# A change to a kernel

A Trainium2 kernel in Tile for eight cores. Each change is traced through the code before it is run; then its result is given, and at the end why.

## The inputs

From the reference program:

~~~python
D_MODEL = 2048
BATCH = 1
SEQ = 256
DEPTH = 1
PLE_DIM = 256
MIX_W = D_MODEL
HGRN_W = MIX_W // 2
CONV_W = MIX_W - HGRN_W
HGRN_HEAD_DIM = 128
HGRN_HEADS = HGRN_W // HGRN_HEAD_DIM
HGRN_CHUNK = 64
CONV_K = 3
CONV_GROUPS = 8
D_FF = 5632
EPS = 1e-6
MIX_IN = 4 * HGRN_W + 3 * CONV_W
SPLITS = [HGRN_W, 2 * HGRN_W, 3 * HGRN_W, 4 * HGRN_W,
          4 * HGRN_W + CONV_W, 4 * HGRN_W + 2 * CONV_W]
kernel_name = "hymba_hgrn2_shortconv_macaron"
_first_inputs = setup_float32
_narrow_inputs = setup_float32
~~~

The reference program's inputs, by name, type and shape, before any split over the cores:

~~~text
x: bfloat16 [1, 256, 2048]
p: bfloat16 [1, 1, 256, 256]
norm_ffn1: bfloat16 [1, 2048]
ffn1_gate: bfloat16 [1, 2048, 5632]
ffn1_up: bfloat16 [1, 2048, 5632]
ffn1_down: bfloat16 [1, 5632, 2048]
norm_mix: bfloat16 [1, 2048]
w_in: bfloat16 [1, 2048, 7168]
conv_w: bfloat16 [1, 3, 1024]
hgrn_lb_logits: bfloat16 [2, 1024]
hgrn_norm: bfloat16 [1, 128]
conv_norm: bfloat16 [1, 1024]
w_out: bfloat16 [1, 2048, 2048]
norm_ffn2: bfloat16 [1, 2048]
ffn2_gate: bfloat16 [1, 2048, 5632]
ffn2_up: bfloat16 [1, 2048, 5632]
ffn2_down: bfloat16 [1, 5632, 2048]
norm_ple: bfloat16 [1, 2048]
w_ple: bfloat16 [1, 256, 2048]
w_ple_gate: bfloat16 [1, 2048, 2048]
norm_final: bfloat16 [2048]
~~~

## The kernel

This version passes the check below.

~~~python
import concourse.bass as bass
from concourse import mybir
BF = mybir.dt.bfloat16
F32 = mybir.dt.float32
F32R = mybir.dt.float32r
ACT = mybir.ActivationFunctionType
OP = mybir.AluOpType
AX = mybir.AxisListType
ENG = mybir.EngineType
ALL = ("core_a", "core_b", "hbm")
GROUPS = [list(range(8))]
D = 2048
EPS = 1e-6
LN_MIN = -44.0
def input_shard_spec():
    return {
        "ffn1_gate": (None, None, ALL),
        "ffn1_up": (None, None, ALL),
        "ffn1_down": (None, ALL, None),
        "ffn2_gate": (None, None, ALL),
        "ffn2_up": (None, None, ALL),
        "ffn2_down": (None, None, ALL),
        "norm_mix": (None, ALL),
        "norm_ffn2": (None, ALL),
        "norm_ple": (None, ALL),
        "norm_final": (ALL,),
        "conv_w": (None, None, ALL),
        "hgrn_lb_logits": (None, ALL),
        "conv_norm": (None, ALL),
        "w_out": (None, None, ALL),
        "w_ple": (None, None, ALL),
        "w_ple_gate": (None, None, ALL),
    }
def kernel(tc, ins, outs):
    nc = tc.nc
    with tc.sbuf_pool(name="sb", bufs=1) as sb, tc.psum_pool(name="ps", bufs=6) as ps:
        with tc.manual_schedule(engines={ENG.PE, ENG.SP, ENG.Activation, ENG.DVE, ENG.Pool}):
            build(tc, nc, ins, outs, sb, ps)
def build(tc, nc, ins, outs, sb, ps):
    def st(shape, dt=BF, name="t"):
        return sb.tile(shape, dt, name=name, tag=name, bufs=1)
    RV = [[st([128, 8, 128], BF, f"RV{h}{i}") for i in range(2)] for h in range(2)]
    U = [[st([128, 8, 128], BF, f"U{h}{i}") for i in range(2)] for h in range(2)]
    SSR = [[st([128, 8, 2 if n == 3 else 1], F32, f"SSR{n}_{h}") for h in range(2)] for n in range(4)]
    AC = [[st([128, 8, 128], BF, f"AC{h}{j}") for j in range(6)] for h in range(2)]
    shared = [t[:] for t in U[0] + U[1] + RV[0] + RV[1] + AC[0] + AC[1]] + [t[:] for n in SSR for t in n]
    with tc.collective(replica_groups=GROUPS, shared_outs=shared, sems=44) as cc:
        body(tc, nc, ins, outs, sb, ps, cc, RV, U, SSR, AC)
def body(tc, nc, ins, outs, sb, ps, cc, RV, U, SSR, AC):
    V, A, P, T = nc.vector, nc.scalar, nc.gpsimd, nc.tensor
    def bank(dt=F32, tag="bk"):
        return ps.tile([128, 512 if dt == F32 else 1024], dt, tag=tag, name=tag, bufs=6 if tag == "bk" else 2)
    def st(shape, dt=BF, name="t", tag=None, bufs=1):
        return sb.tile(shape, dt, name=name, tag=tag or name, bufs=bufs)
    dmas = []
    throttle = [0]
    def wload(out, in_):
        i = nc.sync.dma_start(out=out, in_=in_)
        if throttle[0]:
            tc.add_manual_dep(
                i.ins, dmas[-throttle[0]].ins.name,
                mybir.DependencyInfo(mybir.DependencyClass.Sync, mybir.DependencyReason.DATA),
                reason="queue depth",
            )
        dmas.append(i)
        return i
    def rowdma(out, in_):
        nc.scalar.dma_start(out=out, in_=in_)
    x = ins["x"][0]
    xv = x.rearrange("(h t) c -> t h c", h=2)
    xall = st([128, 2, 2048], BF, "xall", tag="S")
    xt = [xall[:, :, 512 * q:512 * q + 512] for q in range(4)]
    rows1 = st([16, 128], BF, "rows1")
    rowdma(rows1[:], ins["norm_ffn1"][0].rearrange("(k p) -> k p", p=128))
    rows = st([16, 128], BF, "rows")
    V.memset(rows[:], 0.0)
    lbl = st([2, 128], BF, "lbl")
    pt = st([128, 2, 256], BF, "pt")
    wple = st([128, 2, 256], BF, "wple")
    gfin = st([128, 256], BF, "gfin")
    gsrc = [ins["ffn1_gate"][0], ins["ffn2_gate"][0]]
    usrc = [ins["ffn1_up"][0], ins["ffn2_up"][0]]
    dsrc = [ins["ffn1_down"][0], ins["ffn2_down"][0]]
    kviews = [lambda a: a.rearrange("(k p) f -> p k f", p=128),
              lambda a: a.rearrange("(r i p) f -> p i r f", i=2, p=128)]
    def wsl(f, a, kk, n0, n1, c0, c1):
        if f == 0:
            return kviews[0](a)[:, 4 * kk + n0:4 * kk + n1, c0:c1]
        i, q = divmod(kk, 2)
        return kviews[1](a)[:, i, 4 * q + n0:4 * q + n1, c0:c1]
    W = [{}, {}]
    def load_g1(f, kk, mid=None):
        for m, src in ((0, gsrc[f]), (1, usrc[f])):
            W[f][m, kk] = st([128, 4, 384], BF, f"w{m}_{kk}")
        for n0, n1 in ((0, 2), (2, 4)) if f or mid else ((0, 4),):
            for m, src in ((0, gsrc[f]), (1, usrc[f])):
                wload(W[f][m, kk][:, n0:n1], wsl(f, src, kk, n0, n1, 0, 384))
            if mid and n0 == 0:
                wload(xt[mid], xv[:, :, 512 * mid:512 * mid + 512])
    def load_g2(f, kk):
        t = st([128, 4, 640], BF, f"w2_{kk}")
        for n0, n1 in ((0, 2), (2, 4)) if f else ((0, 4),):
            wload(t[:, n0:n1, 0:320], wsl(f, gsrc[f], kk, n0, n1, 384, 704))
            wload(t[:, n0:n1, 320:640], wsl(f, usrc[f], kk, n0, n1, 384, 704))
        W[f][2, kk] = t
    def load_down(f):
        Wd = []
        for j in range(6):
            n = 128 if j < 5 else 64
            t = st([128, D], BF, f"wd{j}") if j < 5 else wd5
            for c in range(2):
                o = t[0:n, 1024 * c:1024 * c + 1024]
                if f == 0:
                    wload(o, dsrc[0][128 * j:128 * j + n, 1024 * c:1024 * c + 1024])
                    small()
                elif j == 5:
                    wload(t[64 * c:64 * c + 64, 0:1024].rearrange("p (m c) -> p m c", m=4),
                          dsrc[1].rearrange("(m e k) c -> e k m c", e=2, k=704)[c, 640:704])
                else:
                    wload(o.rearrange("p (r c) -> p r c", r=4),
                          dsrc[1].rearrange("(r k) c -> k r c", r=8)[128 * j:128 * j + n, 4 * c:4 * c + 4])
            Wd.append(t)
        return Wd
    wd5 = st([128, D], BF, "wd5")
    def kmap(f, k):
        if f == 0:
            return divmod(k, 4)
        r, i = divmod(k, 2)
        return 2 * i + r // 4, r % 4
    def lhs(f, j, m, k):
        kk, r = kmap(f, k)
        if j < 3:
            return W[f][m, kk][:, r, 128 * j:128 * j + 128]
        c = 256 if j == 5 else (j - 3) * 128 + 384 * m
        return W[f][2, kk][:, r, c:c + 128]
    ones_bf = st([128, 128], BF, "ones_bf")
    V.memset(ones_bf[:], 1.0)
    mtab = st([128, 1], F32, "mtab")
    mhalf = st([128, 1], F32, "mhalf")
    V.memset(mhalf[:], -0.5)
    epst = st([128, 1], F32, "epst")
    V.memset(epst[:], EPS)
    tiny = st([128, 1], F32, "tiny")
    V.memset(tiny[:], 1e-30)
    ident = st([128, 128], BF, "ident")
    P.affine_select(ident[:], ones_bf[:], [[-1, 128]], OP.is_equal, 0.0, base=0, channel_multiplier=1)
    P.memset(wd5[64:128, :], 0.0)
    A.activation(mtab[:], mhalf[:], ACT.Silu)
    identf = st([128, 128], F32, "identf")
    V.tensor_copy(identf[:], ident[:])
    identr = st([128, 128], F32R, "identr")
    V.tensor_copy(identr[:], ident[:])
    wload(xt[0][:, :, 0:256], xv[:, :, 0:256])
    wload(xt[0][:, :, 256:512], xv[:, :, 256:512])
    for kk in range(3):
        load_g1(0, kk, kk + 1)
    load_g1(0, 3)
    load_g2(0, 0)
    load_g2(0, 1)
    pid = nc.sync.partition_id()
    load_g2(0, 2)
    smalls = [(rows[o:e, :], src) for o, e, src in (
        (0, 2, ins["norm_mix"][0].rearrange("(k p) -> k p", p=128)),
        (2, 4, ins["norm_ffn2"][0].rearrange("(k p) -> k p", p=128)),
        (4, 6, ins["norm_ple"][0].rearrange("(k p) -> k p", p=128)),
        (6, 9, ins["conv_w"][0]), (9, 10, ins["hgrn_norm"][:, :]), (10, 11, ins["conv_norm"][:, :]))]
    smalls.append((lbl[:], ins["hgrn_lb_logits"][:, :]))
    def small():
        if smalls:
            wload(*smalls.pop(0))
    load_g2(0, 3)
    Wd1 = load_down(0)
    def rstd_pre(ssum, n, name, c=1.0):
        ms = st([128, 1], F32, name + "_ms")
        V.tensor_scalar(ms[:], ssum, c / n, c * EPS, op0=OP.mult, op1=OP.add)
        return ms
    def rstd_pow(ms, name, dt=F32):
        r = st([128, 1], dt, name + "_r")
        P.tensor_tensor(r[:], ms[:], mhalf[:], op=OP.pow)
        return r
    def bcast(out, r, copy=None):
        b = bank(tag="t")
        T.matmul(b[:, 0:128], r[:].to_broadcast([128, 128]), identr[:], start=True, stop=True)
        if copy is V:
            V.tensor_copy(out, b[:, 0:128])
        else:
            A.copy(out, b[:, 0:128])
    def warm(n):
        b = bank()
        for _ in range(n):
            T.matmul(b[:, 0:128], ones_bf[:], ones_bf[:], start=True, stop=True)
    warm(18)
    gains1 = st([128, 16], F32, "gains1")
    gb = bank(BF, tag="t")
    T.transpose(gb[:, 0:16], rows1[:], ident[0:16, 0:16])
    V.tensor_copy(gains1[:], gb[:, 0:16])
    u1t = st([128, 16, 256], BF, "u1t")
    ssx = st([128, 2, 4], F32, "ssx")
    def xtr(kp):
        b = bank(BF, tag="t")
        for q in range(2):
            k = 2 * kp + q
            for h in range(2):
                T.transpose(b[:, q * 256 + h * 128:q * 256 + h * 128 + 128],
                            xt[k // 4][:, h, 128 * (k % 4):128 * (k % 4) + 128], ident[:])
        k = 2 * kp
        V.tensor_scalar(u1t[:, k, :], b[:, 0:256], gains1[:, k:k + 1], None, op0=OP.mult)
        A.mul(u1t[:, k + 1, :], b[:, 256:512], gains1[:, k + 1:k + 2])
    def xsq(q):
        for h in range(2):
            junk = st([128, 512], BF, "junk")
            A.activation(junk[:], xt[q][:, h, :], ACT.Square, accum_out=ssx[:, h, q:q + 1])
    acts = [[st([128, 128], BF, f"act{h}_{j}") for j in range(6)]
            for h in range(2)]
    for h in range(2):
        P.memset(acts[h][5][64:128, :], 0.0)
    def outs_of(hs):
        return [(h, 0 if len(hs) == 1 else 128 * h) for h in hs]
    ffn2 = [False]
    def gmul(b, R, n, p0=0, p1=128, name="gt"):
        g = st([p1 - p0, n], BF, name, bufs=2)
        V.tensor_tensor(g[:], b[p0:p1, 0:n], R[p0:p1], op=OP.mult)
        s = st([p1 - p0, n], BF, name + "s", bufs=2)
        A.activation(s[:], g[:], ACT.Silu)
        return s
    def ev(hs, j, s, u):
        p = 64 if j == 5 else 128
        for h, o in outs_of(hs):
            V.tensor_tensor(acts[h][j][0:p], s[0:p, o:o + 128], u[0:p, o:o + 128], op=OP.mult)
            if ffn2[0]:
                if j == 5:
                    V.tensor_tensor(acts[h][5][64:128], s[0:64, o:o + 128], u[0:64, o:o + 128], op=OP.mult)
                ag(AC[h][j][:], acts[h][j][:])
    def evac1(hs, j, b, R, n):
        s = gmul(b, R, n)
        u = st([128, n], BF, "ut", bufs=2)
        V.tensor_tensor(u[:], b[:, n:2 * n], R, op=OP.mult)
        ev(hs, j, s, u)
    def evac2(hs, bb, R, n):
        b5 = bb[5]
        s5 = gmul(b5, R, n, 0, 64, "g5")
        u3 = st([128, n], BF, "ut", bufs=2)
        V.tensor_tensor(u3[0:64], b5[64:128, 0:n], R[64:128], op=OP.mult)
        yield
        b3 = bb[3]
        s3 = gmul(b3, R, n)
        V.tensor_tensor(u3[64:128], b3[0:64, n:2 * n], R[0:64], op=OP.mult)
        ev(hs, 3, s3, u3)
        u4 = st([128, n], BF, "ut", bufs=2)
        V.tensor_tensor(u4[0:64], b3[64:128, n:2 * n], R[64:128], op=OP.mult)
        yield
        b4 = bb[4]
        s4 = gmul(b4, R, n)
        V.tensor_tensor(u4[64:128], b4[0:64, n:2 * n], R[0:64], op=OP.mult)
        ev(hs, 4, s4, u4)
        u5 = st([64, n], BF, "u5")
        V.tensor_tensor(u5[:], b4[64:128, n:2 * n], R[64:128], op=OP.mult)
        ev(hs, 5, s5, u5)
        yield
    def gmm(f, b, j, m, ks, rhs, n):
        for k in ks:
            T.matmul(b[:, m * n:m * n + n], lhs(f, j, m, k), rhs(k), start=(k == FIRST and m == 0), stop=(k == LAST),
                     skip_group_check=True)
    R1 = st([128, 256], F32, "R1")
    FIRST, LAST = 0, 15
    rhs1 = lambda k: u1t[:, k, :]
    xtr(0)
    xtr(1)
    xsq(0)
    warm(12)
    bks = [bank() for _ in range(3)]
    for kp in range(8):
        for j in range(3):
            for m in range(2):
                gmm(0, bks[j], j, m, (2 * kp, 2 * kp + 1), rhs1, 256)
        if kp + 2 < 8:
            xtr(kp + 2)
            if kp % 2:
                xsq((kp + 1) // 2)
    LV = [64, 32, 16, 8, 4, 2, 1]
    Mx = st([128, 9, 128], BF, "Mx")
    Mk = st([128, 8, 128], BF, "Mk")
    P.memset(Mk[:], 0.0)
    def level(li, L):
        nb = 64 // L
        v = Mx[:, li, :].rearrange("p (b h i) -> p b h i", h=2, i=L)
        one = ones_bf[:, 0:64].rearrange("p (b i) -> p b i", i=L)
        P.affine_select(v[:, :, 1, :], one, [[-2 * L, nb], [0, L]], OP.is_ge, 0.0, base=-L, channel_multiplier=1)
        P.affine_select(v[:, :, 1, :], v[:, :, 1, :], [[2 * L, nb], [1, L]], OP.is_ge, 0.0, base=L, channel_multiplier=-1)
        P.affine_select(v[:, :, 0, :], one, [[-2 * L, nb], [-1, L]], OP.is_ge, 0.0, base=-1, channel_multiplier=1)
        P.affine_select(v[:, :, 0, :], v[:, :, 0, :], [[2 * L, nb], [0, L]], OP.is_ge, 0.0, base=L - 1, channel_multiplier=-1)
        m = Mk[:, li, :].rearrange("p (b h i) -> p b h i", h=2, i=L)
        P.affine_select(m[:, :, 1, :], one, [[-2 * L, nb], [0, L]], OP.is_ge, 0.0, base=0, channel_multiplier=1)
        P.affine_select(m[:, :, 1, :], m[:, :, 1, :], [[2 * L, nb], [0, L]], OP.is_ge, 0.0, base=L - 1, channel_multiplier=-1)
    sst = st([128, 2], F32, "sst")
    V.tensor_reduce(sst[:], ssx[:], axis=AX.X, op=OP.add)
    xr = [st([128, 256], F32, f"xr{h}", tag=f"hB{h}") for h in range(2)]
    pid_t = T.partition_id()
    xown = xall[:].rearrange("t h (s i c) -> t h s i c", s=8, i=2)
    for h in range(2):
        b = bank(BF, tag="t")
        for i in range(2):
            T.transpose(b[:, i * 128:i * 128 + 128], xown[:, h, bass.ds(pid_t, 1), i, :].rearrange("t a c -> t (a c)"), ident[:])
        A.copy(xr[h][:], b[:, 0:256])
    ms = [rstd_pre(sst[:, h:h + 1], D, f"n1_{h}") for h in range(2)]
    r1 = [rstd_pow(ms[h], f"n1_{h}", F32R) for h in range(2)]
    PARTS = ((5, 0), (3, 0), (3, 1), (4, 0), (4, 1))
    GB = [{}, {}]
    for j in (5, 3, 4):
        GB[0][j] = bank()
    def g2_part(h, j, m, ks):
        gmm(0, GB[h][j], j, m, ks, lambda k: u1t[:, k, 128 * h:128 * h + 128], 128)
    for j, m in PARTS:
        g2_part(0, j, m, range(0, 4))
    for h in range(2):
        bcast(R1[:, 128 * h:128 * h + 128], r1[h], V)
    for j in range(3):
        evac1((0, 1), j, bks[j], R1[:], 256)
    for li in range(7):
        level(li, LV[li])
    P.tensor_copy(Mk[:, 7, :], ident[:])
    P.affine_select(Mx[:, 7, :], ones_bf[:], [[-1, 128]], OP.is_ge, 0.0, base=-1, channel_multiplier=1)
    P.affine_select(Mx[:, 8, :], ones_bf[:], [[1, 128]], OP.is_ge, 0.0, base=0, channel_multiplier=-1)
    for kk in (1, 2):
        for j, m in PARTS:
            g2_part(0, j, m, range(4 * kk, 4 * kk + 4))
    e2 = [evac2((h,), GB[h], R1[:, 128 * h:128 * h + 128], 128) for h in range(2)]
    for j, m in PARTS:
        g2_part(0, j, m, range(12, 16))
        if m == 1 or j == 5:
            next(e2[0])
    for j, m in PARTS[:3]:
        if m == 0:
            GB[1][j] = bank()
        g2_part(1, j, m, range(16))
        if m == 1 or j == 5:
            next(e2[1])
    throttle[0] = 4
    wsrc = ins["w_in"][0].rearrange("(r i p) (s h c) -> p i r s h c", p=128, i=2, s=7, h=8)
    wfv = st([128, 2, 8, 2, 128], BF, "wfv")
    win = {}
    def load_in(s, t):
        for i in range(2):
            for q in range(2):
                wload(t(i)[:, 4 * q:4 * q + 4], wsrc[:, i, 4 * q:4 * q + 4, s, bass.ds(pid, 1), :].rearrange("p r a c -> p r (a c)"))
    load_in(1, lambda i: wfv[:, i, :, 0, :])
    load_in(2, lambda i: wfv[:, i, :, 1, :])
    for s in (0, 5, 6, 4, 3):
        ts = {0: AC[0][0:2], 5: AC[0][2:4], 6: AC[1][0:2], 4: AC[1][2:4], 3: AC[1][4:6]}[s]
        win[s] = ts
        load_in(s, lambda i: ts[i][:])
    wout = st([128, 2, 8, 256], BF, "wout")
    wos = ins["w_out"][0].rearrange("(i r p) c -> p i r c", i=2, p=128)
    for i in (1, 0):
        for q in range(2):
            wload(wout[:, i, 4 * q:4 * q + 4], wos[:, i, 4 * q:4 * q + 4])
    for kk in range(4):
        load_g1(1, kk)
    throttle[0] = 5
    for kk in range(4):
        load_g2(1, kk)
    throttle[0] = 4
    def ple_p():
        pT = st([128, 2, 256], BF, "pT", tag="QE")
        for h in range(2):
            b = bank(BF)
            for i in range(2):
                T.transpose(b[:, i * 128:i * 128 + 128], pt[:, h, i * 128:i * 128 + 128], ident[:])
            V.tensor_copy(pT[:, :, h * 128:h * 128 + 128], b[:, 0:256].rearrange("p (a b) -> p a b", a=2))
        yield
        for h in range(2):
            b = bank()
            for i in range(2):
                T.matmul(b[:, 0:256], pT[:, i, h * 128:h * 128 + 128], wple[:, i, :], start=(i == 0), stop=(i == 1))
            t = st([128, 256], F32, f"pw{h}")
            V.tensor_scalar(t[:], b[:, 0:256], 0.5, None, op0=OP.mult)
            pw.append(t)
    pw = []
    if True:
        Sall = st([128, 4, 8, 128], BF, "S")
        S = [[Sall[:, 2 * h + i] for i in range(2)] for h in range(2)]
        sem_i = [0]
        def xchg(out, in_, **kw):
            s = cc.sems[sem_i[0]]
            sem_i[0] += 1
            inc = cc.remote_dma_broadcast_einops(out, in_, remote_sem=s, **kw)
            cc.wait_inc(s, inc, acquire=[out])
        def a2a(out, in_):
            xchg(out, in_, rearrange="R p S f -> S p R f")
        def ag(out, in_):
            xchg(out, in_, repeat="R p f -> S p R f")
        def down_mm(h, Wd, b, bi, js):
            i, r0 = bi // 2, 4 * (bi % 2)
            for c in range(4):
                for j in js:
                    co = (2 * (r0 + c) + i) * 128
                    T.matmul(b[:, c * 128:c * 128 + 128], Wd[j][:, co:co + 128], acts[h][j][:],
                             start=(c == 0 and j == 0), stop=(j == 5), skip_group_check=True)
        def down_ev(h, b, bi):
            i, r0 = bi // 2, 4 * (bi % 2)
            dst = S[h][i][:, r0:r0 + 4, :].rearrange("p a b -> p (a b)")
            if bi % 2:
                A.activation(dst, b[:], ACT.Copy, scale=0.5)
                a2a(RV[h][i][:], S[h][i])
            else:
                V.tensor_scalar(dst, b[:], 0.5, None, op0=OP.mult)
        def down(h, Wd, split):
            bks = [None] * 4
            if split:
                for bi in range(4):
                    bks[bi] = bank()
                    down_mm(h, Wd, bks[bi], bi, range(3))
                    yield
            for bi in range(4):
                if not split:
                    bks[bi] = bank()
                down_mm(h, Wd, bks[bi], bi, range(3, 6) if split else range(6))
                down_ev(h, bks[bi], bi)
                yield
        def run(g):
            for _ in g:
                pass
        def prep(h, hprev, gcol):
            for i in range(2):
                t = st([128, 128], F32, f"hpg{h}{i}")
                A.mul(t[:], hprev[:, 128 * i:128 * i + 128], gains[:, gcol + i:gcol + i + 1])
                K[h]["hpg", i] = t
        def rs_piece(h, i, hprev, hn, gcol, sq=True):
            b = bank(tag="t")
            for r in range(8):
                T.matmul(b[:, 0:128], ident[:], RV[h][i][:, r, :], start=(r == 0), stop=(r == 7))
            pub_piece(h, i, b[:, 0:128], hprev, hn, gcol, sq=sq)
        K = [{}, {}]
        SQ = [st([128, 256], BF, f"sq{h}") for h in range(2)]
        def square(h, i, hn):
            sl = slice(128 * i, 128 * i + 128)
            A.activation(SQ[h][:, sl], hn[:, sl], ACT.Square)
        def pub_piece(h, i, b, hprev, hn, gcol, half=False, sq=True):
            m = st([128, 128], BF, f"hg{h}{i}")
            g = gainh if half else gains
            V.scalar_tensor_tensor(m[:], b, g[:, gcol + i:gcol + i + 1], K[h]["hpg", i][:], op0=OP.mult, op1=OP.add)
            ag(U[h][i][:], m[:])
            sl = slice(128 * i, 128 * i + 128)
            V.scalar_tensor_tensor(hn[:, sl], b, 0.5 if half else 1.0, hprev[:, sl], op0=OP.mult, op1=OP.add)
            if sq:
                square(h, i, hn)
        def ssum_send(h, n):
            b = bank(tag="t")
            T.matmul(b[:, 0:1], SQ[h][:, 0:128], ones_bf[:, 0:1], start=True, stop=False)
            T.matmul(b[:, 0:1], SQ[h][:, 128:256], ones_bf[:, 0:1], start=False, stop=True)
            c = st([128, 1], F32, f"ssc{n}_{h}")
            V.tensor_copy(c[:], b[:, 0:1])
            ag(SSR[n][h][:], c[:])
        def ssum_recv(h, n, c=1.0, dt=F32):
            tot = st([128, 1], F32, f"tot{n}_{h}")
            V.tensor_reduce(tot[:], SSR[n][h][:].rearrange("p r f -> p (r f)"), axis=AX.X, op=OP.add)
            return rstd_pow(rstd_pre(tot[:], D, f"rs{n}_{h}", c), f"rs{n}_{h}", dt)
        dA = down(0, Wd1, True)
        for _ in range(4):
            next(dA)
        GB[1][4] = bank()
        g2_part(1, 4, 0, range(16))
        gains = st([128, 16], F32, "gains")
        gb = bank(BF, tag="t")
        T.transpose(gb[:, 0:16], rows[:], ident[0:16, 0:16])
        V.tensor_copy(gains[:], gb[:, 0:16])
        gainh = st([128, 16], F32, "gainh")
        V.tensor_scalar(gainh[:], gb[:, 0:16], 0.5, None, op0=OP.mult)
        run(dA)
        g2_part(1, 4, 1, range(16))
        next(e2[1])
        prep(0, xr[0], 0)
        dB = down(1, Wd1, True)
        h1 = [st([128, 256], F32, f"h1_{h}", tag=f"hA{h}") for h in range(2)]
        next(dB)
        rs_piece(0, 0, xr[0], h1[0], 0)
        next(dB)
        rs_piece(0, 1, xr[0], h1[0], 0)
        next(dB)
        next(dB)
        ssum_send(0, 0)
        prep(1, xr[1], 0)
        dl = st([128, 128], F32, "dl")
        sgn = st([2, 128], BF, "sgn")
        P.affine_select(sgn[:], ones_bf[0:2, :], [[0, 128]], OP.is_equal, -1.0, base=0, channel_multiplier=1)
        db = bank(tag="t")
        T.matmul(db[:, 0:128], sgn[:], lbl[:], start=True, stop=True)
        A.activation(dl[:], db[:, 0:128], ACT.Tanh, scale=0.5)
        lb = st([128, 128], F32, "lb")
        V.tensor_scalar(lb[:], dl[:], 0.5, 0.5, op0=OP.mult, op1=OP.add)
        omlb2 = st([128, 128], F32, "omlb2")
        V.tensor_scalar(omlb2[:], dl[:], -0.25, 0.25, op0=OP.mult, op1=OP.add)
        for _ in range(3):
            next(dB)
        rM = [ssum_recv(0, 0), None]
        run(dB)
        Wd2 = load_down(1)
        wload(pt[:], ins["p"][0, 0].rearrange("(h t) c -> t h c", h=2))
        wload(wple[:], ins["w_ple"][0].rearrange("(k p) c -> p k c", p=128))
        wload(gfin[:], ins["norm_final"][:].unsqueeze(0).to_broadcast([128, 256]))
        wpg = st([128, 2, 8, 256], BF, "wpg", tag="u1t")
        wpgs = ins["w_ple_gate"][0].rearrange("(r i p) c -> p i r c", i=2, p=128)
        for i in range(2):
            for q in range(2):
                wload(wpg[:, i, 4 * q:4 * q + 4], wpgs[:, i, 4 * q:4 * q + 4])
        ucv = [st([128, 130], BF, f"ucv{h}") for h in range(2)]
        V.memset(ucv[0][:, 0:2], 0.0)
        MID = [128, 128]
        def uk(h, i, r):
            return U[h][i][:, r, :]
        def fv(h, i, n):
            if i == 0:
                K[h]["bfv", n] = bank()
            b = K[h]["bfv", n]
            for r in range(8):
                T.matmul(b[:, 0:128], uk(h, i, r), wfv[:, i, r, n, :],
                         start=(i == 0 and r == 0), stop=(i == 1 and r == 7))
        def proj(b, o, w, h):
            for i in range(2):
                for r in range(8):
                    T.matmul(b[:, o:o + 128], w[i][:, r, :], uk(h, i, r), start=(i == 0 and r == 0 and o == 0),
                             stop=(i == 1 and r == 7), skip_group_check=True)
        def rb(h):
            K[h]["R"] = st(MID, F32, f"RM{h}")
            rr = st([128, 1], F32R, f"rMr{h}")
            V.tensor_copy(rr[:], rM[h][:])
            bcast(K[h]["R"][:], rr, V)
        def fchain(h):
            bfv, rt = K[h]["bfv", 0], rM[h]
            rh = st([128, 1], F32, f"rMh{h}")
            V.tensor_scalar(rh[:], rt[:], 0.5, None, op0=OP.mult)
            th = st(MID, F32, "fth")
            A.activation(th[:], bfv[:, 0:128], ACT.Tanh, scale=rh[:])
            V.scalar_tensor_tensor(th[:], th[:], 1.0, omlb2[:], op0=OP.add, op1=OP.mult)
            f = st(MID, F32, "ff")
            V.tensor_tensor(f[:], th[:], lb[:], op=OP.add)
            lf = st(MID, BF, "lf")
            A.activation(lf[:], f[:], ACT.Ln, bias=tiny[:])
            kk = st(MID, BF, "kk")
            V.tensor_scalar(kk[:], f[:], -1.0, 1.0, op0=OP.mult, op1=OP.add)
            K[h].update(lf=lf, kk=kk)
        def vtok(h):
            vt = st(MID, BF, f"vt{h}")
            A.mul(vt[:], K[h]["bfv", 1][:, 0:128], rM[h][:])
            K[h]["vt"] = vt
        def silu2(b, h, name):
            z = st(MID, F32, "z" + name)
            V.scalar_tensor_tensor(z[:], b, 0.5, K[h]["R"][:], op0=OP.mult, op1=OP.mult)
            th = st(MID, F32, "th" + name)
            A.activation(th[:], z[:], ACT.Tanh)
            return z, th
        def qz(h):
            K[h]["zt"] = silu2(K[h]["bq"][:, 0:128], h, "q")
        def qs_(h):
            z, th = K[h]["zt"]
            qs = st(MID, BF, "qs")
            V.scalar_tensor_tensor(qs[:], th[:], 1.0, z[:], op0=OP.add, op1=OP.mult)
            K[h]["qs"] = qs
        def expo(h):
            lf = K[h]["lf"]
            bx = [bank() for _ in range(2)]
            E = st([128, 8, 128], BF, "E")
            Ef = E[:].rearrange("p l t -> p (l t)")
            for i in range(2):
                n = 4 if i == 0 else 3
                T.matmul(bx[i][:, 0:n * 128], lf[:], Mx[:, 4 * i:4 * i + n, :].rearrange("p l t -> p (l t)"),
                         start=True, stop=True, skip_group_check=True)
                if i:
                    T.matmul(bx[i][:, 384:512], lf[:], Mx[:, 7 + h, :], start=False, stop=True, skip_group_check=True)
                A.activation(Ef[:, 512 * i:512 * i + 512], bx[i][:], ACT.Exp)
            bt = bank(BF, tag="t")
            T.transpose(bt[:, 0:128], K[h]["kk"][:], ident[:])
            kT = st(MID, BF, "kT")
            V.tensor_copy(kT[:], bt[:, 0:128])
            KE = st([128, 8, 128], BF, f"KE{h}")
            QE = st([128, 8, 128], BF, "QE")
            K[h].update(E=E, KE=KE, QE=QE, kT=kT)
        def sc_dve(h, i):
            E, KE, QE, kT, qs = [K[h][n] for n in ("E", "KE", "QE", "kT", "qs")]
            nk, nq = (4, 4) if i == 0 else ((8, 7) if h == 0 else (7, 8))
            lo = 4 * i
            V.tensor_tensor(KE[:, lo:nk, :], E[:, lo:nk, :], kT[:].unsqueeze(1).to_broadcast([128, nk - lo, 128]), op=OP.mult)
            V.tensor_tensor(QE[:, lo:nq, :], E[:, lo:nq, :], qs[:].unsqueeze(1).to_broadcast([128, nq - lo, 128]), op=OP.mult)
        def sc_mm(h, i):
            KE, QE, kT, qs = [K[h][n] for n in ("KE", "QE", "kT", "qs")]
            lo = 4 * i
            b = K[h]["bs", i] = bank()
            for l in range(lo, lo + 4):
                a, b_ = (KE[:, l, :], QE[:, l, :]) if l < 7 else (kT[:], qs[:])
                T.matmul(b[:, (l % 4) * 128:(l % 4) * 128 + 128], a, b_, start=True, stop=True)
            if i and h == 1:
                bcx = bank(tag="t")
                T.matmul(bcx[:, 0:128], K[0]["KE"][:, 7, :], QE[:, 7, :], start=True, stop=True)
                Sc = st(MID, BF, "Sc")
                A.copy(Sc[:], bcx[:, 0:128])
                K[h]["Sc"] = Sc
        def smask(h, i):
            if i == 0:
                K[h]["Sm"] = st([128, 8, 128], BF, "Sm")
            V.tensor_tensor(K[h]["Sm"][:, 4 * i:4 * i + 4, :].rearrange("p l t -> p (l t)"), K[h]["bs", i][:],
                            Mk[:, 4 * i:4 * i + 4, :].rearrange("p l t -> p (l t)"), op=OP.mult)
        def conv_u(h):
            bc, R = K[h]["bc"], K[h]["R"]
            cr = st(MID, BF, "cr")
            V.tensor_tensor(cr[:], bc[:, 0:128], R[:], op=OP.mult)
            vr = st(MID, BF, "vr")
            V.tensor_tensor(vr[:], bc[:, 128:256], R[:], op=OP.mult)
            V.tensor_tensor(ucv[h][:, 2:130], cr[:], vr[:], op=OP.mult)
            if h == 1:
                V.tensor_copy(ucv[1][:, 0:2], ucv[0][:, 128:130])
        def conv_y(h):
            y = st(MID, F32, f"yc{h}")
            V.tensor_scalar(y[:], ucv[h][:, 0:128], gains[:, 6:7], None, op0=OP.mult)
            V.scalar_tensor_tensor(y[:], ucv[h][:, 1:129], gains[:, 7:8], y[:], op0=OP.mult, op1=OP.add)
            V.scalar_tensor_tensor(y[:], ucv[h][:, 2:130], gains[:, 8:9], y[:], op0=OP.mult, op1=OP.add)
            K[h]["y"] = y
        def conv2(h):
            bc, R, y = K[h]["bc"], K[h]["R"], K[h]["y"]
            br = st(MID, F32, "br")
            V.tensor_tensor(br[:], K[h]["bb"][:, 0:128], R[:], op=OP.mult)
            V.tensor_tensor(y[:], y[:], br[:], op=OP.mult)
            sqy = st(MID, BF, "sqy")
            V.tensor_tensor(sqy[:], y[:], y[:], op=OP.mult)
            K[h]["sqy"] = sqy
        def norm_a(h, sq, name):
            bn = bank(tag="t")
            T.matmul(bn[:, 0:1], sq[:], ones_bf[:, 0:1], start=True, stop=True)
            K[h][name] = rstd_pow(rstd_pre(bn[:, 0:1], 128, f"{name}{h}"), f"{name}{h}", F32R)
        def norm_b(h, name):
            bb = bank(tag="t")
            T.matmul(bb[:, 0:128], K[h][name][:].to_broadcast([128, 128]), identr[:], start=True, stop=True)
            return bb[:, 0:128]
        def conv_send(h):
            rn = norm_b(h, "ny")
            m = st(MID, BF, f"ym{h}1")
            V.scalar_tensor_tensor(m[:], K[h]["y"][:], gains[:, 10:11], rn, op0=OP.mult, op1=OP.mult)
            ag(RV[h][1][:], m[:])
        def gz(h):
            K[h]["gzt"] = silu2(K[h]["bg"][:, 0:128], h, "g")
        def gchain(h):
            z, th = K[h]["gzt"]
            gs = st(MID, F32, "gs")
            V.scalar_tensor_tensor(gs[:], th[:], 1.0, z[:], op0=OP.add, op1=OP.mult)
            K[h]["gs"] = gs
        def omm(h):
            bo = bank()
            Sm = K[h]["Sm"]
            if h == 1:
                T.matmul(bo[:, 0:128], K[0]["vt"][:], K[h]["Sc"][:], start=True, stop=False)
            for l in range(8):
                T.matmul(bo[:, 0:128], K[h]["vt"][:], Sm[:, l, :], start=(l == 0 and h == 0), stop=(l == 7))
            sqo = st(MID, BF, "sqo")
            A.activation(sqo[:], bo[:, 0:128], ACT.Square)
            K[h].update(bo=bo, sqo=sqo)
        def o_fin(h):
            bo = K[h]["bo"]
            o1 = st(MID, F32, "o1")
            V.scalar_tensor_tensor(o1[:], bo[:, 0:128], gains[:, 9:10], K[h]["gs"][:], op0=OP.mult, op1=OP.mult)
            K[h]["o1"] = o1
        def o_send(h):
            rn = norm_b(h, "no")
            m = st(MID, BF, f"ym{h}0")
            V.tensor_tensor(m[:], K[h]["o1"][:], rn, op=OP.mult)
            ag(RV[h][0][:], m[:])
        h2 = [st([128, 256], F32, f"h2_{h}", tag=f"hB{h}") for h in range(2)]
        def wout_mm(h, i):
            last = "bw" in K[h]
            if not last:
                K[h]["bw"] = [bank() for _ in range(2)]
            for c in range(2):
                b = K[h]["bw"][c]
                for r in range(8):
                    T.matmul(b[:, 0:128], wout[:, i, r, c * 128:c * 128 + 128],
                             RV[h][i][:, r, :], start=(not last and r == 0), stop=(last and r == 7))
                if last:
                    pub_piece(h, c, b[:, 0:128], h1[h], h2[h], 2)
        def pj(h, name, w):
            K[h][name] = bank()
            proj(K[h][name], 0, win[w], h)
        def pcv(h):
            K[h]["bc"] = bank()
            proj(K[h]["bc"], 0, win[5], h)
            proj(K[h]["bc"], 128, win[6], h)
        def pc1(h):
            K[h]["bc"] = bank()
            proj(K[h]["bc"], 0, win[5], h)
        def pv1(h):
            proj(K[h]["bc"], 128, win[6], h)
        for i in range(2):
            fv(0, i, 0)
        rb(0)
        fchain(0)
        pj(0, "bq", 0)
        qz(0)
        rs_piece(1, 0, xr[1], h1[1], 0, False)
        fv(0, 0, 1)
        rs_piece(1, 1, xr[1], h1[1], 0, False)
        qs_(0)
        expo(0)
        fv(0, 1, 1)
        square(1, 0, h1[1])
        square(1, 1, h1[1])
        vtok(0)
        pc1(0)
        sc_dve(0, 0)
        sc_dve(0, 1)
        fv(1, 0, 0)
        ssum_send(1, 0)
        sc_mm(0, 0)
        sc_mm(0, 1)
        prep(0, h1[0], 2)
        smask(0, 0)
        smask(0, 1)
        fv(1, 1, 0)
        omm(0)
        rM[1] = ssum_recv(1, 0)
        for i in range(2):
            fv(1, i, 1)
        pv1(0)
        rb(1)
        fchain(1)
        norm_a(0, K[0]["sqo"], "no")
        pj(1, "bq", 0)
        qz(1)
        pj(0, "bb", 4)
        conv_u(0)
        conv_y(0)
        pj(0, "bg", 3)
        gz(0)
        expo(1)
        conv2(0)
        gchain(0)
        pc1(1)
        norm_a(0, K[0]["sqy"], "ny")
        o_fin(0)
        o_send(0)
        vtok(1)
        qs_(1)
        pv1(1)
        sc_dve(1, 0)
        conv_send(0)
        sc_dve(1, 1)
        sc_mm(1, 0)
        smask(1, 0)
        pj(1, "bg", 3)
        sc_mm(1, 1)
        smask(1, 1)
        gz(1)
        wout_mm(0, 0)
        prep(1, h1[1], 2)
        conv_u(1)
        wout_mm(0, 1)
        omm(1)
        conv_y(1)
        gchain(1)
        A.activation(mtab[:], mhalf[:], ACT.Silu)
        pj(1, "bb", 4)
        norm_a(1, K[1]["sqo"], "no")
        o_fin(1)
        conv2(1)
        ssum_send(0, 1)
        r2 = [None, None]
        R2 = [st(MID, F32, f"R2_{h}") for h in range(2)]
        KS = [2 * r + i for i in range(2) for r in range(8)]
        def gu2a(h):
            bks = [bank() for _ in range(3)]
            rhs = lambda k: uk(h, k % 2, k // 2)
            for kk in range(4):
                for j in range(3):
                    for m in range(2):
                        gmm(1, bks[j], j, m, KS[4 * kk:4 * kk + 4], rhs, 128)
                yield
            for j in range(3):
                evac1((h,), j, bks[j], R2[h][:], 128)
                yield
        def gu2b(h):
            b5, b3, b4 = [bank() for _ in range(3)]
            rhs = lambda k: uk(h, k % 2, k // 2)
            e2 = evac2((h,), {5: b5, 3: b3, 4: b4}, R2[h][:], 128)
            parts = ((b5, 5, 0), (b3, 3, 0), (b3, 3, 1), (b4, 4, 0), (b4, 4, 1))
            for kk in range(3):
                for b, j, m in parts:
                    gmm(1, b, j, m, KS[4 * kk:4 * kk + 4], rhs, 128)
                yield
            for b, j, m in parts:
                gmm(1, b, j, m, KS[12:], rhs, 128)
                if m == 1 or j == 5:
                    next(e2)
                yield
        def pair5(h):
            a5 = AC[h][5][:].rearrange("p (m e) f -> p m e f", e=2)
            V.tensor_copy(a5[64:128, :, 0, :], a5[64:128, :, 1, :])
        def down2(h):
            bks = [bank() for _ in range(2)]
            def mm(i, js):
                for j in js:
                    if j == 5:
                        for m in range(4):
                            T.matmul(bks[i][:, 0:128], Wd2[5][:, 256 * m + 128 * i:256 * m + 128 * i + 128], AC[h][5][:, 2 * m, :],
                                     start=False, stop=(m == 3))
                        continue
                    for r in range(8):
                        T.matmul(bks[i][:, 0:128], Wd2[j][:, 256 * r + 128 * i:256 * r + 128 * i + 128], AC[h][j][:, r, :],
                                 start=(j == 0 and r == 0), stop=False)
            for js in ((0, 1), (2, 3)):
                if js[0]:
                    pair5(h)
                mm(0, js)
                mm(1, js)
                yield
            for i in range(2):
                mm(i, (4, 5))
                pub_piece(h, i, bks[i][:, 0:128], h2[h], h3[h], 4, True)
                yield
        def step(g, n):
            for _ in range(n):
                next(g)
        h3 = [st([128, 256], F32, f"h3_{h}", tag=f"hA{h}") for h in range(2)]
        ffn2[0] = True
        gA = gu2a(0)
        next(gA)
        o_send(1)
        norm_a(1, K[1]["sqy"], "ny")
        next(gA)
        conv_send(1)
        r2[0] = ssum_recv(0, 1, dt=F32R)
        step(gA, 2)
        bcast(R2[0][:], r2[0], V)
        wout_mm(1, 0)
        next(gA)
        wout_mm(1, 1)
        step(gA, 2)
        prep(0, h2[0], 4)
        gA = gu2b(0)
        next(gA)
        ssum_send(1, 1)
        next(gA)
        r2[1] = ssum_recv(1, 1, dt=F32R)
        prep(1, h2[1], 4)
        gB = gu2a(1)
        step(gB, 3)
        run(gA)
        step(gB, 1)
        bcast(R2[1][:], r2[1])
        run(gB)
        gB = gu2b(1)
        run(gB)
        A.activation(mtab[:], mhalf[:], ACT.Tanh)
        hT = [None, None]
        def hT_mm(h):
            b = bank(tag="t")
            for i in range(2):
                T.transpose(b[:, i * 128:i * 128 + 128], h3[h][:, i * 128:i * 128 + 128], identf[:])
            t = st([128, 256], F32, f"hT{h}")
            A.copy(t[:], b[:, 0:256])
            hT[h] = t
        r3 = [None, None]
        def ple_mm(h, c):
            b = bank()
            for i in range(2):
                for r in range(8):
                    T.matmul(b[:, 0:128], uk(h, i, r), wpg[:, i, r, 128 * c:128 * c + 128], start=(i == 0 and r == 0), stop=(i == 1 and r == 7))
            K[h]["bp", c] = b
        rf = []
        HF = [[st(MID, F32, f"hf{h}{c}") for c in range(2)] for h in range(2)]
        TH = [[st(MID, F32, f"th{h}{c}") for c in range(2)] for h in range(2)]
        FS = [st([128, 2], F32, f"fs{h}") for h in range(2)]
        def pth(h, c):
            A.activation(TH[h][c][:], K[h]["bp", c][:, 0:128], ACT.Tanh, scale=r3[h][:])
        def pgate(h, c):
            V.scalar_tensor_tensor(HF[h][c][:], TH[h][c][:], 1.0, pw[h][:, 128 * c:128 * c + 128], op0=OP.add, op1=OP.mult)
        def padd(h, c):
            V.tensor_tensor(HF[h][c][:], HF[h][c][:], hT[h][:, 128 * c:128 * c + 128], op=OP.add)
        def psq(h, c):
            jk = st(MID, BF, "jk")
            A.activation(jk[:], HF[h][c][:], ACT.Square, accum_out=FS[h][:, c:c + 1])
            if c:
                ag(SSR[3][h][:], FS[h][:])
        def pfin(h, c, eng):
            F = st(MID, BF, f"F{h}{c}")
            eng.tensor_tensor(F[:], HF[h][c][:], gfin[:, 128 * c:128 * c + 128], op=OP.mult)
            ag(RV[h][c][:], F[:])
        tots = [st([128, 1], F32, f"tot3_{h}") for h in range(2)]
        OUT = [st([128, 8, 2, 128], BF, f"o{h}", tag=f"w2_{h}") for h in range(2)]
        def ftot(h):
            V.tensor_reduce(tots[h][:], SSR[3][h][:].rearrange("p r f -> p (r f)"), axis=AX.X, op=OP.add)
        def frstd(h):
            rf.append(rstd_pow(rstd_pre(tots[h][:], D, f"rs3_{h}"), f"rs3_{h}"))
        def fout(h, q, i, eng):
            sl = slice(4 * q, 4 * q + 4)
            if eng is A:
                A.activation(OUT[h][:, sl, i, :], RV[h][i][:, sl, :], ACT.Copy, scale=rf[h][:])
            else:
                V.tensor_scalar(OUT[h][:, sl, i, :], RV[h][i][:, sl, :], rf[h][:], None, op0=OP.mult)
        def fstore(h, q):
            eng = nc.scalar if q and h else nc.sync
            eng.dma_start(out=outs[0][0, h * 128:h * 128 + 128, 1024 * q:1024 * q + 1024],
                          in_=OUT[h][:, 4 * q:4 * q + 4].rearrange("p r i c -> p (r i c)"))
        dA, dB = down2(0), down2(1)
        next(dA)
        next(dA)
        next(dB)
        run(dA)
        next(dB)
        pp = ple_p()
        next(pp)
        ssum_send(0, 2)
        hT_mm(0)
        next(dB)
        run(pp)
        next(dB)
        r3[0] = ssum_recv(0, 2, 4.0)
        ple_mm(0, 0)
        ssum_send(1, 2)
        hT_mm(1)
        ple_mm(0, 1)
        pth(0, 0)
        r3[1] = ssum_recv(1, 2, 4.0)
        pgate(0, 0)
        padd(0, 0)
        pth(0, 1)
        pfin(0, 0, P)
        pgate(0, 1)
        padd(0, 1)
        ple_mm(1, 0)
        psq(0, 0)
        pth(1, 0)
        psq(0, 1)
        pfin(0, 1, P)
        pgate(1, 0)
        padd(1, 0)
        pfin(1, 0, V)
        ple_mm(1, 1)
        pth(1, 1)
        psq(1, 0)
        pgate(1, 1)
        ftot(0)
        padd(1, 1)
        frstd(0)
        psq(1, 1)
        pfin(1, 1, V)
        fout(0, 0, 0, V)
        fout(0, 0, 1, V)
        fstore(0, 0)
        fout(0, 1, 0, A)
        ftot(1)
        fout(0, 1, 1, V)
        fstore(0, 1)
        frstd(1)
        fout(1, 0, 0, V)
        fout(1, 0, 1, V)
        fstore(1, 0)
        fout(1, 1, 0, A)
        fout(1, 1, 1, V)
        fstore(1, 1)
~~~

## The check

Each version is built for the chip and then run in the instruction-level simulator with its race detector on. The run must end, and the outputs must be finite and agree with the reference within bounds. A version can fail by a data race, a semaphore race, a deadlock, NaN or inf, wrong values, a read of memory that it has not written, or a refusal by the build. The simulator fills memory that was never written with NaN and refuses most reads of bytes that still belong to an earlier tile. Tile gives a tile its slot at its first write; tiles of one tag take their slots in the order in which the code first writes them, while other ready work may be reordered; a deadlock over slots is found when the kernel is built.

## Change 1, to the kernel above

~~~diff
--- before.py
+++ after.py
@@ -228,9 +228,7 @@
         for h, o in outs_of(hs):
             V.tensor_tensor(acts[h][j][0:p], s[0:p, o:o + 128], u[0:p, o:o + 128], op=OP.mult)
             if ffn2[0]:
-                if j == 5:
-                    V.tensor_tensor(acts[h][5][64:128], s[0:64, o:o + 128], u[0:64, o:o + 128], op=OP.mult)
-                ag(AC[h][j][:], acts[h][j][:])
+                ag(AC[h][j][0:p], acts[h][j][0:p])
     def evac1(hs, j, b, R, n):
         s = gmul(b, R, n)
         u = st([128, n], BF, "ut", bufs=2)
@@ -480,6 +478,9 @@
         next(dB)
         ssum_send(0, 0)
         prep(1, xr[1], 0)
+        for _ in range(3):
+            next(dB)
+        rM = [ssum_recv(0, 0), None]
         dl = st([128, 128], F32, "dl")
         sgn = st([2, 128], BF, "sgn")
         P.affine_select(sgn[:], ones_bf[0:2, :], [[0, 128]], OP.is_equal, -1.0, base=0, channel_multiplier=1)
@@ -490,9 +491,6 @@
         V.tensor_scalar(lb[:], dl[:], 0.5, 0.5, op0=OP.mult, op1=OP.add)
         omlb2 = st([128, 128], F32, "omlb2")
         V.tensor_scalar(omlb2[:], dl[:], -0.25, 0.25, op0=OP.mult, op1=OP.add)
-        for _ in range(3):
-            next(dB)
-        rM = [ssum_recv(0, 0), None]
         run(dB)
         Wd2 = load_down(1)
         wload(pt[:], ins["p"][0, 0].rearrange("(h t) c -> t h c", h=2))
@@ -789,7 +787,7 @@
                 yield
         def pair5(h):
             a5 = AC[h][5][:].rearrange("p (m e) f -> p m e f", e=2)
-            V.tensor_copy(a5[64:128, :, 0, :], a5[64:128, :, 1, :])
+            V.tensor_copy(a5[64:128, :, 0, :], a5[0:64, :, 1, :])
         def down2(h):
             bks = [bank() for _ in range(2)]
             def mm(i, js):
@@ -873,7 +871,7 @@
             V.tensor_tensor(HF[h][c][:], HF[h][c][:], hT[h][:, 128 * c:128 * c + 128], op=OP.add)
         def psq(h, c):
             jk = st(MID, BF, "jk")
-            A.activation(jk[:], HF[h][c][:], ACT.Square, accum_out=FS[h][:, c:c + 1])
+            A.activation(jk[:], HF[h][c][:], ACT.Square, scale=D ** -0.5, accum_out=FS[h][:, c:c + 1])
             if c:
                 ag(SSR[3][h][:], FS[h][:])
         def pfin(h, c, eng):
@@ -885,7 +883,9 @@
         def ftot(h):
             V.tensor_reduce(tots[h][:], SSR[3][h][:].rearrange("p r f -> p (r f)"), axis=AX.X, op=OP.add)
         def frstd(h):
-            rf.append(rstd_pow(rstd_pre(tots[h][:], D, f"rs3_{h}"), f"rs3_{h}"))
+            r = st([128, 1], F32, f"rs3_{h}")
+            P.scalar_tensor_tensor(r[:], tots[h][:], EPS, mhalf[:], op0=OP.add, op1=OP.pow)
+            rf.append(r)
         def fout(h, q, i, eng):
             sl = slice(4 * q, 4 * q + 4)
             if eng is A:
@@ -918,15 +918,15 @@
         r3[1] = ssum_recv(1, 2, 4.0)
         pgate(0, 0)
         padd(0, 0)
+        pfin(0, 0, V)
         pth(0, 1)
-        pfin(0, 0, P)
+        psq(0, 0)
         pgate(0, 1)
         padd(0, 1)
         ple_mm(1, 0)
-        psq(0, 0)
+        psq(0, 1)
+        pfin(0, 1, V)
         pth(1, 0)
-        psq(0, 1)
-        pfin(0, 1, P)
         pgate(1, 0)
         padd(1, 0)
         pfin(1, 0, V)
~~~

### Trace

1. Hunks, in order.
   - `ev`: the second j == 5 write, into `acts[h][5][64:128]`, goes; the exchange becomes `ag(AC[h][j][0:p], acts[h][j][0:p])`, with p = 64 for j = 5.
   - Three steps of `dB` and `ssum_recv(0, 0)` move ahead of the `dl`/`sgn`/`db`/`lb`/`omlb2` block.
   - `pair5` reads `a5[0:64, :, 1, :]` instead of `a5[64:128, :, 1, :]`.
   - `psq` gains `scale=D ** -0.5`.
   - `frstd` becomes one `P.scalar_tensor_tensor` into a new tile `rs3_{h}`.
   - The tail moves `pfin(0, 0)`, `psq(0, 0)`, `psq(0, 1)` and `pfin(0, 1)`; both `pfin` calls go from P to V.

2. For j = 0 to 4, p = 128, so `[0:p]` is the whole tile as before. For j = 5, the input is [64,128] and the output is [64,8,128], under "R p f -> S p R f". The pattern's p binds to 64 on both sides. The wait is `cc.wait_inc(s, inc, acquire=[out])` with the `inc` that the same call returned, so no hand-written count is tied to 128. How the builder forms a 64-partition broadcast is not printed.

3. Are the bytes that the down projection reads all written? The read is `AC[h][5][:, 2 * m, :]`, 128 partitions of slots 0, 2, 4, 6. Rows 0:64 of slot 2m come from the exchange, from rank 2m. Rows 64:128 now come only from `pair5`, which writes `a5[64:128, :, 0, :]`. With "p (m e) f", e = 2, index (m, 0) is slot 2m. For m = 0, 1, 2, 3 the destinations are slots 0, 2, 4, 6 and the sources are slots 1, 3, 5, 7. Every read element has a writer. Rows 64:128 of odd slots stay unwritten in `AC[0][5]`, or hold old `win[3]` data in `AC[1][5]`, and no line reads them afterwards.

4. Are the values right? Formerly row 64+q of odd slot 2m+1 held the duplicate product of s and u from rank 2m+1. Now row q of that slot holds the same product from the first `V.tensor_tensor`. `Wd2[5]` is filled from "(m e k) c -> e k m c" with `t[64 * c:64 * c + 64...]`, so its rows 64:128 belong to e = 1, rank 2m+1. The copy puts exactly that rank there.

5. Is a copy from partitions 0:64 to 64:128 legal? It has one SBUF input, with input start 0 and output start 64. The Trainium skill's VectorE hang condition needs two SBUF tensor inputs starting in different quadrants in the earlier instruction; a single-input copy is not one. If an earlier such instruction existed, this copy's changed output quadrant would matter. The nearby `evac2` operations read one PSUM and one SBUF tensor, and the `ev` pairs both start at 0. The input and output are disjoint, so the overlap hazard of the two-port mode does not arise.

6. Ordering of that copy: it reads rows 0:64, which lie in the acquired `out`, so the reception precedes it. In `AC[1][5]` rows 64:128 last held `win[3]`, read by the `pj(1, "bg", 3)` matmuls; the copy's overwrite is a local dependency on TensorE that Tile tracks. In `down2`, `pair5(h)` is written before `mm(i, (4, 5))`, giving a tracked read after write. Remote writes cover only half the former rows. A remote `AC[1]` send follows that core's `ssum_recv(1, 1)`, which needs this core's contribution, and that follows its `bg` use. That chain is unchanged.

7. Moved `dB` steps. `down` with split has four first yields, then one per bi. Four `next(dB)` calls precede the move; the three moved ones run bi = 0, 1, 2, and the later `run(dB)` runs bi = 3. The step total is unchanged. The moved steps take no new bank, since `bks` are already held, and `db` keeps its place in tag "t" after the bank of `ssum_send(0, 0)`.

8. Can the earlier receive deadlock? V now waits in `ssum_recv(0, 0)` for `SSR[0][0]`; Pool's pow follows, then `sgn` on Pool, then `db` on PE, then bi = 3. Thus PE's last part waits for every core's `SSR[0][0]`. The sends come from `ssum_send(0, 0)`, earlier on every core, and need only `RV[0]`, sent in `run(dA)`. Nothing needed by that send is in bi = 3 or the `dl` block. No cycle forms. `lb` and `omlb2` are first read in `fchain(0)`, much later, and `rM` is likewise first read in `rb(0)`.

9. `psq`: Square of x·2048^-0.5 sums to sum(x²)/2048 over the eight ranks and two columns. `D` is the module constant, not rebound in `body`. ScalarE computes `func(scale * in + bias)`, so the scale is squared too, as required. `frstd` then gives (tot + EPS)^-0.5, against the old (tot/2048 + EPS)^-0.5 on the unscaled total. These are equal up to rounding.

10. The operand forms: `scalar_tensor_tensor(out, in0, scalar, in1)` matches the V uses, where a float scalar appears as `1.0`. All tiles are fp32 [128,1] in SBUF, so Pool meets no PSUM. Pow is already run on Pool by `rstd_pow`. Whether Pool accepts this particular instruction is not stated by the Trainium skill; that is a remaining doubt. `mhalf` is set by a memset at the start, and `tots[h]` by `ftot(h)` before each `frstd(h)`. The name `rs3_{h}` meets no other tile: the former names had suffixes, and `ssum_recv` stops at n = 2.

11. Tail order. `padd(0, 0)` precedes `pfin(0, 0, V)` and `psq(0, 0)`; `padd(0, 1)` precedes `psq(0, 1)` and `pfin(0, 1, V)`. ScalarE now runs pth(0,1), psq(0,0), psq(0,1), pth(1,0); the last needs `ple_mm(1, 0)`, written before it. Exchange order remains RV[0][0], SSR[3][0], RV[0][1], the same on every core, so semaphore indices agree and the count of 44 is untouched. `ftot(0)` still follows the send of `SSR[3][0]`. The V `pfin` reads HF fp32 and gfin bf16, both at partition 0, the form `pfin(1, 0, V)` already uses.

12. Weighing: no race, unwritten read or wrong value emerges from the traced lines. What remains is a refusal at build, of Pool's `scalar_tensor_tensor` or of the 64-partition exchange. The riskiest new access is the matmul's read of rows 64:128 of `AC[h][5]`, closed by `V.tensor_copy(a5[64:128, :, 0, :], a5[0:64, :, 1, :])`. The forecast is a pass, with H the likeliest miss.

Verdict before the run: it passes the check (chance of passing: 80 in 100).

### Result

The version was refused by the build.

~~~text
ValueError: I-2669: Engine Pool is invalid for TensorScalarPtr instruction. Must be DVE. A scalar_tensor_tensor runs only on the Vector engine (DVE), and the compiler refuses the program. Use nc.vector.scalar_tensor_tensor
~~~

## Trying a fix

The build refuses Pool for a `scalar_tensor_tensor`, which it names TensorScalarPtr and allows only on DVE. The change's rewritten `frstd` calls `P.scalar_tensor_tensor`, the kernel's only use of that form on Pool; steps 10 and 12 left it as a doubt. The repair must supply (tot + EPS)^-0.5 without dividing by `D`, because `psq` already squares the scale `D ** -0.5`. `rstd_pre` with n = 1 gives tot * 1.0 + EPS on DVE, and `rstd_pow` takes the power with Pool's `tensor_tensor`, which the passing kernel uses. Moving the fused instruction to DVE, as the message suggests, would rest on a DVE pow that no printed line uses. The scaled square stays.

~~~diff
--- before.py
+++ after.py
@@ -884,7 +884,5 @@
             V.tensor_reduce(tots[h][:], SSR[3][h][:].rearrange("p r f -> p (r f)"), axis=AX.X, op=OP.add)
         def frstd(h):
-            r = st([128, 1], F32, f"rs3_{h}")
-            P.scalar_tensor_tensor(r[:], tots[h][:], EPS, mhalf[:], op0=OP.add, op1=OP.pow)
-            rf.append(r)
+            rf.append(rstd_pow(rstd_pre(tots[h][:], 1, f"rs3_{h}"), f"rs3_{h}"))
         def fout(h, q, i, eng):
             sl = slice(4 * q, 4 * q + 4)
~~~

No `scalar_tensor_tensor` is left on Pool, and both instructions that replace it have forms and tile names that the passing kernel built. Space is that of the passing kernel, and no semaphore is added. The refusal could have hidden a fault in the 64-partition exchange or in the copy from rows 0:64 to rows 64:128, which no run has tried yet. Their waits and writers trace cleanly, so a pass is likely. Chance of passing: 84 in 100.

The patched version passed the check.

The patched version passed the check and was not run on a chip. The pass confirms that the refusal is gone and that it hid no second fault that the check sees in the rest of the change. The patch cures the fault. It gives up only the fused add and power of `frstd`: the eps is again added by a `V.tensor_scalar`, now with the factor 1.0. No hunk was tested alone.

## Why change 1 failed

The rule comes from the build's message: a `scalar_tensor_tensor` is taken by the Vector engine alone, whatever its shapes, values or order. Before the change these lines kept to it: `rstd_pre` did the scale and the eps with a `V.tensor_scalar`, and `rstd_pow` put only a `tensor_tensor` on Pool.

On a chip. The build refuses this version, so no program exists and nothing reaches a chip.

The trace in hindsight. Step 10 reached the deciding point and did not settle it. It held that the operand form "matches the V uses" and that "Pow is already run on Pool by `rstd_pow`". Both are true, but neither bears on whether Pool takes the instruction: the Pool pow is a `tensor_tensor`. The step did leave Pool's acceptance as "a remaining doubt", and step 12 named a refusal at build as what remained, yet both passed over a printed hint. Every `scalar_tensor_tensor` in the kernel before the change is on `V`, and the old code split this very calculation into a `V.tensor_scalar` and a Pool `tensor_tensor`. That pattern pointed at the rule without stating it.

Step 12 set the 64-partition exchange beside it as the other possible refusal. The patched version keeps that exchange, the `pair5` copy, the moved `dB` steps and the `psq` scale, and it passes. Step 5 also misnamed what changed in the `pair5` copy: its output starts at partition 64 before and after, and only its input start moved, from 64 to 0. That slip has no bearing on the refusal.

To carry over. When a change fuses two operations into one `scalar_tensor_tensor`, check that it is issued on the Vector engine; an ALU op such as pow running on Pool in a `tensor_tensor` does not show that Pool takes the fused instruction.
